# A change to a kernel

A Trainium2 kernel in raw Bass. Each change is traced through the code before it is run; then its result is given, and at the end why.

## The inputs

From the reference program:

~~~python
D_MODEL = 1024
BATCH = 1
SEQ = 128
DEPTH = 1
DEC_BATCH = 1
DEC_SEQ = 512
PAST_LEN = 128
GRID_W = 64
POOL_WIDTH = 512
POOL_GROUPS = 4
POOL_GROUP_DIM = POOL_WIDTH // POOL_GROUPS
POOL_WINDOWS = (2, 4, 8, 16)
N_RET_HEADS = 4
RET_DK = 128
RET_DV = 256
RET_QK_WIDTH = N_RET_HEADS * RET_DK
RET_V_WIDTH = N_RET_HEADS * RET_DV
IN_WIDTH = POOL_WIDTH + 2 * RET_QK_WIDTH + 2 * RET_V_WIDTH
RET_CHUNK = 128
N_BRANCHES = 2
N_EXPERTS = 16
EXPERT_FF = 2816
EC_CAPACITY_FACTOR = 2
ROPE_BASE = 10000.0
EPS = 1e-6
kernel_name = "hybrid_pool_retention_ec_moe_diffusion_step"
_drawn_inputs = setup_inputs
def setup_inputs(seed: int = 0) -> dict:
    key = jax.random.key(seed)
    ks = jax.random.split(key, 26)
    f32 = jnp.float32
    nrm = lambda k, shape, s: jax.random.normal(k, shape, f32) * s
    gamma0 = 1.0 - 2.0 ** (-5.0 - np.arange(N_RET_HEADS, dtype=np.float32))
    decay_init = jnp.asarray(np.log(-np.log(gamma0)).astype(np.float32))
    return {
        "x_prompt": nrm(ks[0], (BATCH, SEQ, D_MODEL), 1.0),
        "x_sample": nrm(ks[1], (DEC_BATCH, DEC_SEQ, D_MODEL), 1.0),
        "c": nrm(ks[2], (DEC_BATCH, D_MODEL), 1.0),
        "state_ret": nrm(ks[3], (DEC_BATCH, DEPTH, 2, N_RET_HEADS, RET_DK, RET_DV), 1.0),
        "c_ctx": nrm(ks[4], (D_MODEL,), 1.0),
        "w_ada": nrm(ks[5], (DEPTH, D_MODEL, 6 * D_MODEL), 0.5 * D_MODEL ** -0.5),
        "b_ada": nrm(ks[6], (DEPTH, 6 * D_MODEL), 0.02),
        "norm1_g": 1.0 + nrm(ks[7], (DEPTH, D_MODEL), 0.02),
        "w_in": nrm(ks[8], (DEPTH, D_MODEL, IN_WIDTH), D_MODEL ** -0.5),
        "w_pool": nrm(ks[9], (DEPTH, POOL_GROUPS, POOL_GROUP_DIM, POOL_GROUP_DIM), POOL_GROUP_DIM ** -0.5),
        "pool_scale": 1.0 + nrm(ks[10], (DEPTH, POOL_WIDTH), 0.02),
        "w_pool_out": nrm(ks[11], (DEPTH, POOL_WIDTH, D_MODEL), POOL_WIDTH ** -0.5),
        "ret_decay": decay_init[None, None, :] + nrm(ks[12], (DEPTH, 2, N_RET_HEADS), 0.05),
        "ret_gn_g": 1.0 + nrm(ks[13], (DEPTH, RET_V_WIDTH), 0.02),
        "w_ret_out": nrm(ks[14], (DEPTH, RET_V_WIDTH, D_MODEL), RET_V_WIDTH ** -0.5),
        "w_branch_gate": nrm(ks[15], (DEPTH, D_MODEL, N_BRANCHES * D_MODEL), D_MODEL ** -0.5),
        "b_branch_gate": nrm(ks[16], (DEPTH, N_BRANCHES * D_MODEL), 0.02),
        "w_out": nrm(ks[17], (DEPTH, D_MODEL, D_MODEL), D_MODEL ** -0.5),
        "norm2_g": 1.0 + nrm(ks[18], (DEPTH, D_MODEL), 0.02),
        "w_router": nrm(ks[19], (DEPTH, D_MODEL, N_EXPERTS), D_MODEL ** -0.5),
        "w_exp_gate": nrm(ks[20], (DEPTH, N_EXPERTS, D_MODEL, EXPERT_FF), D_MODEL ** -0.5),
        "w_exp_up": nrm(ks[21], (DEPTH, N_EXPERTS, D_MODEL, EXPERT_FF), D_MODEL ** -0.5),
        "w_exp_down": nrm(ks[22], (DEPTH, N_EXPERTS, EXPERT_FF, D_MODEL), EXPERT_FF ** -0.5),
        "final_norm_g": 1.0 + nrm(ks[23], (D_MODEL,), 0.02),
    }
def setup_inputs(seed=0):
    import zlib
    import numpy as np
    out = dict(_drawn_inputs(seed))
    spreads = {}
    factors = {'pool_scale': 8.0,
     'ret_gn_g': 8.0,
     'b_branch_gate': 8.0,
     'norm2_g': 8.0,
     'final_norm_g': 2.907}
    for name, (base, spread) in spreads.items():
        noise = np.random.default_rng([zlib.crc32(name.encode()), seed]).standard_normal(out[name].shape)
        drawn = base * np.exp(spread * noise) if base else spread * noise
        out[name] = __import__('jax').numpy.asarray(drawn.astype(out[name].dtype))
    for name, factor in factors.items():
        out[name] = (out[name] * factor).astype(out[name].dtype)
    return out
~~~

## The kernel

This version passes the check below. Parts that the changes do not touch are left out, as marked.

~~~python
import numpy as np
import concourse.bass as bass
from concourse import mybir
from contextlib import ExitStack
F32 = mybir.dt.float32
F32R = mybir.dt.float32r
I32 = mybir.dt.int32
U32 = mybir.dt.uint32
ALU = mybir.AluOpType
ACT = mybir.ActivationFunctionType
AX = mybir.AxisListType
P = 128
D = 1024
KT = D // P
L_S, L_P = 512, 128
NS = L_S // P
NT = NS + 1
T = L_S + L_P
# ... lines 19 to 21 left out
H = 4
DK = 128
DV = 256
# ... lines 25 to 29 left out
EPS = 1e-6
WB = 2048
RAW_T = 3
SPLIT_T = 2
PIECES = 8
WHOLE = 12
ORDER = (4, 0, 1, 2, 3)
# ... lines 37 to 40 left out
FH = FF // 2
CHUNKS = ((0, 512), (512, 1024), (1024, FH))
EB = 2 * FH
# ... lines 44 to 46 left out
SPLIT_E = 3
DOWN_AT, DOWN_N = (0, 3, 6, 9), (3, 3, 3, 2)
# ... lines 49 to 51 left out
C_ID, C_DPL, C_DMI, C_QF, C_QB, C_KP, C_COS, C_SIN, C_EDGE, C_END = (
    0, 128, 256, 384, 512, 640, 642, 642 + 512, 642 + 1024, 642 + 1024 + 64)
def shape_tables():
# ... lines 55 to 76 left out
            t[:, C_EDGE + 16 * g + e] = w / min(w, e + w // 2)
            t[:, C_EDGE + 16 * g + 8 + e] = w / min(w, 8 - e + w // 2)
# ... lines 79 to 109 stand in the diff
        if b[0] != "wo":
            engine = "act" if b[0] in ("g", "u", "sr", "sp") else "dve"
            n = 4 if b[0] == "po" else 2
# ... lines 113 to 117 left out
    for kind in ("q", "k"):
# ... lines 119 to 124 left out
    for lt in ORDER:
# ... lines 126 to 131 left out
class Plan:
    def __init__(self, units, banks):
        self.at = {u: i for i, (u, _) in enumerate(units)}
        self.engine = [e for _, e in units]
# ... lines 136 to 139 left out
    def full(self, u):
        return self.at[u] + 1
    def previous(self, u):
        i = self.at[u] - len(self.banks)
# ... lines 144 to 149 stand in the diff
ACC = Plan(acc_units(), (0, 1, 2, 3, 4))
LAST_IN = {ACC.banks[i % 5]: i for i in range(ACC.n - 5, ACC.n)}
# ... lines 152 to 154 left out
TR = Plan(tr_units(), (5, 6))
def build(nc, x_prompt, x_sample, c, state_ret, c_ctx, w_ada, b_ada, norm1_g, w_in, w_pool, pool_scale,
# ... lines 157 to 159 left out
    with ctx:
        base = 16512
        def at(name, offset, shape, dt=F32):
            return nc.alloc_sbuf_tensor_at(name, shape, dt, offset=base + offset)
        A, X, CC, RT, HT, M0 = 0, 45056, 65536, 116736, 141312, 174080
        act_hi, act_lo = at("act_hi", A, [P, KT, T], F32R), at("act_lo", A + 20480, [P, KT, T], F32R)
# ... lines 166 to 170 left out
        x_sq = at("x_sq", CC + 16384, [P, D])
        xn = at("xn", CC + 22528, [P, 2, D])
        xn_t = at("xn_t", CC + 30720, [P, KT, T])
# ... lines 174 to 184 stand in the diff
        sig_p = at("sig_p", CC + 20480, [P, KT, T])
        raw_t = at("raw_t", RT, [P, RAW_T, WB])
        wt_hi, wt_lo = at("wt_hi", HT, [P, SPLIT_T, WB], F32R), at("wt_lo", HT + 16384, [P, SPLIT_T, WB], F32R)
        place = [M0]
        def misc(name, shape, dt=F32, alias=None):
            size = int(np.prod(shape[1:])) * 4
            size += -size % 32
            if alias is not None:
                return at(name, alias, shape, dt)
            place[0] += size
            return at(name, place[0] - size, shape, dt)
# ... lines 196 to 199 left out
        cols = misc("cols", [P, N_VEC])
        n1g, n2g, gng, pscale, bbg, bada = (cols[:, a:b] for a, b in (
# ... lines 202 to 208 stand in the diff
        cdec = misc("cdec", [P, 2, H])
        kpow = misc("kpow", [P, 2])
        edge = misc("edge", [P, 4, 16])
        mv = misc("mv", [P, NT, 2])
        small = misc("small", [P, 64])
# ... lines 214 to 220 left out
        mask = misc("mask", [P, H, P])
        qfp, qbp = misc("qfp", [P, H, P]), misc("qbp", [P, H, P])
        qk_raw = misc("qk_raw", [P, 2, 256])
        kf, kb = misc("kf", [P, NT, P]), misc("kb", [P, NT, P])
# ... lines 225 to 233 stand in the diff
        rtmp = at("rtmp", dead + 6912, [P, 2, HALF])
        g1_b = at("g1_b", dead + 9472, [P, 2, D])
        gs2_b = at("gs2_b", dead + 17664, [P, 2, D])
        adar = at("adar", dead + 25856, [96, P])
        assert dead + 25856 + 512 <= 229344 - base
        raw_e = [at("raw_e0", CC, [P, PER * EB]), at("raw_e1", A, [P, PER * EB])]
# ... lines 240 to 245 stand in the diff
        r_tmp = [at("r_tmp0", CC + 49152, [P, 512]), at("r_tmp1", dead + 4096, [P, 512])]
        x2_sq = at("x2_sq", RT, [P, D])
# ... lines 248 to 278 left out
        s_cond, s_const, s_decay, s_s0 = sem("s_cond"), sem("s_const"), sem("s_decay"), [sem("s_s0a"), sem("s_s0b")]
        s_pow = sem("s_pow")
        w_landed = [sem(f"w_landed{i}") for i in range(RAW_T)]
        w_hi_done, w_lo_done, ada_done = sem("w_hi_done"), sem("w_lo_done"), sem("ada_done")
        acc_full = sem("acc_full")
        acc_read = {"act": sem("acc_read_act"), "dve": sem("acc_read_dve")}
        tr_full = sem("tr_full")
        tr_read = {"act": sem("tr_read_act"), "dve": sem("tr_read_dve")}
        s_scond, s_ada0, s_ada, s_gs = sem("s_scond"), sem("s_ada0"), sem("s_ada"), sem("s_gs")
# ... lines 288 to 293 left out
        wq_hi_done, wq_lo_done, qk_used = sem("wq_hi_done"), sem("wq_lo_done"), sem("qk_used")
        s_rope = sem("s_rope")
        s_exp, s_lgam, s_marg, s_tab = sem("s_exp"), sem("s_lgam"), sem("s_marg"), sem("s_tab")
        s_kdec, s_qdec = sem("s_kdec"), sem("s_qdec")
        s_state, s_outst, s_stdma = sem("s_state"), sem("s_outst"), sem("s_stdma")
        s_mv, s_osq, s_on = sem("s_mv"), sem("s_osq"), sem("s_on")
# ... lines 300 to 305 left out
        dve_step, act_step = sem("dve_step"), sem("act_step")
# ... lines 307 to 337 left out
        def raw(n):
            return raw_t[:, (n - PIECES) % RAW_T, :]
# ... lines 340 to 418 left out
        def _(pool):
# ... lines 420 to 433 left out
            ):
                pool.dma_start(dst, src).then_inc(s_const, 16)
                n_const += 1
# ... lines 437 to 448 stand in the diff
            def decayed_k(h):
# ... lines 450 to 456 stand in the diff
            start_states(0)
            start_states(1)
            decayed_k(0)
# ... lines 460 to 467 stand in the diff
                                            ALU.mult).then_inc(s_qdec, 1)
                if 1 <= h < H - 1:
# ... lines 470 to 476 stand in the diff
            pool.dma_start(ada_dram, adar[:]).then_inc(s_adaw, 16)
            pool.wait_ge(s_adaw, 16)
            def ada_row(param, cond_i):
                return ada_dram.rearrange("(j s) p -> s j p", s=2)[cond_i:cond_i + 1, 8 * param:8 * param + 8, :]
            for cnd in range(2):
                pool.dma_start(g1_b[:, cnd, :].rearrange("p (j q) -> p j q", j=8),
                               ada_row(2, cnd).to_broadcast([P, 8, P])).then_inc(s_bc, 16)
                pool.dma_start(gs2_b[:, cnd, :].rearrange("p (j q) -> p j q", j=8),
                               ada_row(4, cnd).to_broadcast([P, 8, P])).then_inc(s_bc, 16)
            steps = 0
# ... lines 487 to 578 left out
        def qk_t(kind, lt, tr):
            src = tr(("t", kind, lt))
            dst = (q_t if kind == "q" else k_t)[:, :, lt * P:(lt + 1) * P]
            nc.scalar.activation(dst, src[:, :].rearrange("p (a b) -> p a b", a=H), ACT.Copy).then_inc(tr_read["act"], 1)
        def on_t(h, tr):
            for lt in range(NT):
                src = tr(("on", h, lt))
                nc.scalar.activation(o_t[:, 2 * h:2 * h + 2, lt * P:(lt + 1) * P],
                                     src[:, 0:256].rearrange("p (a b) -> p a b", a=2), ACT.Copy)\
                  .then_inc(tr_read["act"], 1)
        @block.scalar
        def _(act):
            steps = [0]
            def tick(ins):
                steps[0] += 1
                ins.then_inc(act_step, 1)
                act.wait_ge(act_step, steps[0])
            load_vectors(act, 0, 8)
            def split(m):
# ... lines 598 to 626 stand in the diff
            nc.scalar.activation(small[:, 47:48], small[:, 46:47], ACT.Silu).then_inc(s_scond, 1)
            nc.scalar.activation(scond[:], tr(("vec", 0, 0))[:, 0:16].rearrange("p (a b) -> p a b", a=2), ACT.Silu)\
              .then_inc(tr_read["act"], 1)
            act.wait_ge(tr_read["act"], 1)
            nc.scalar.activation(sc_hl[:, 0:2, :], scond[:], ACT.Copy).then_inc(s_scond, 1)
            nc.scalar.activation(small[:, 47:48], small[:, 46:47], ACT.Sqrt).then_inc(s_scond, 1)
            def square(lt):
# ... lines 634 to 638 left out
                nc.scalar.activation(small[:, 16 + lt:17 + lt], small[:, lt:lt + 1], ACT.Sqrt, bias=small[:, 46:47],
                                     scale=1.0 / D).then_inc(s_sqrt, 1)
# ... lines 641 to 662 left out
            def ada_row(b):
                nc.scalar.activation(ada_row_sb[:, b % 2, :], acc(("ada", b, 0))[0:4, 0:256], ACT.Copy)\
                  .then_inc(acc_read["act"], 1)
# ... lines 666 to 705 left out
            def qk_out(kind, lt):
                src = acc((kind, lt))[:, :]
                if kind == "k":
                    act.wait_ge(s_rope, lt + 1)
                nc.scalar.activation(qk_in[:, lt, :], src, ACT.Copy, scale=1.0 if kind == "q" else DK ** -0.5)\
# ... lines 711 to 746 stand in the diff
                kind, i = BLOCKS[m]
                if kind == "wo":
# ... lines 749 to 867 left out
            def root(lt):
                act.wait_ge(act_step, NT + lt + 1)
                nc.scalar.activation(small[:, 16 + lt:17 + lt], small[:, lt:lt + 1], ACT.Sqrt, bias=small[:, 46:47],
                                     scale=1.0 / D).then_inc(s_sqrt, 1)
# ... lines 872 to 879 left out
        def _(dve):
            steps = [0]
            def tick(ins):
                steps[0] += 1
                ins.then_inc(dve_step, 1)
                dve.wait_ge(dve_step, steps[0])
            def split(m):
# ... lines 887 to 908 stand in the diff
                for h in range(H):
                    nc.vector.scalar_tensor_tensor(out=mask[:, h, :], in0=pows[:, 1, :], scalar=lgam[:, 1, h:h + 1],
                                                   in1=mask[:, h, :], op0=ALU.mult, op1=ALU.add).then_inc(s_marg, 1)
            nc.vector.memset(small[:, 46:47], EPS).then_inc(s_eps, 1)
# ... lines 913 to 915 left out
            nc.vector.tensor_tensor(sc_hl[:, 2:4, :], scond[:], sc_hl[:, 0:2, :].bitcast(F32), ALU.subtract).then_inc(s_scond, 1)
# ... lines 917 to 996 left out
            def rotate(s):
# ... lines 998 to 1016 left out
                nc.vector.tensor_tensor(d2, r2, cos_t[:, lt, :].unsqueeze(1).to_broadcast([P, H, DK]), ALU.mult)\
                  .then_inc(dve_step, 1)
                nc.vector.tensor_tensor(tmp[:, :, :, 0], r4[:, :, :, 1], s4[:, :, 0].unsqueeze(1).to_broadcast([P, H, 64]),
                                        ALU.mult).then_inc(dve_step, 1)
                nc.vector.tensor_tensor(tmp[:, :, :, 1], r4[:, :, :, 0], s4[:, :, 1].unsqueeze(1).to_broadcast([P, H, 64]),
                                        ALU.mult).then_inc(dve_step, 1)
                steps[0] += 3
                dve.wait_ge(dve_step, steps[0])
                nc.vector.tensor_tensor(dst, dst, rope_tmp[:], ALU.add).then_inc(s_rope, 1)
# ... lines 1026 to 1089 stand in the diff
                                         bada[:, 16:48].unsqueeze(2).to_broadcast([P, 32, 2]), ALU.add))
            tick(nc.vector.tensor_tensor(ada_t[:, 16:48, :], ada_t[:, 16:48, :], hl[:, :, 2:4], ALU.add))
# ... lines 1092 to 1298 left out
        def _(pe):
            mm = nc.tensor.matmul
            def acc(u):
                before = ACC.previous(u)
                if before:
                    pe.wait_ge(acc_read[before[0]], before[1])
                return bank[ACC.bank(u)]
            def tr(u):
                before = TR.previous(u)
                if before:
                    pe.wait_ge(tr_read[before[0]], before[1])
                return bank[TR.bank(u)]
            def transpose(dst, src):
                n = src.shape[0]
                return nc.tensor.transpose(dst, src, ident[0:n, 0:n])
# ... lines 1314 to 1328 stand in the diff
                for j in range(2):
                    c0 = 32 + 4 * (2 * b + j - 16)
                    ins = transpose(ada_ps[:, c0:c0 + 4], ada_row_sb[:, b % 2, j * P:(j + 1) * P])
                if b == 23:
                    ins.then_inc(ada_done, 1)
            def three(out, pairs, count):
                i = 0
                for a, b in pairs:
# ... lines 1337 to 1361 stand in the diff
                        o = acc(b + (cc, f))[:, 0:HALF]
                        fs = slice(f * HALF, (f + 1) * HALF)
# ... lines 1364 to 1369 stand in the diff
            pe.wait_ge(s_warm0, 1)
            warm_up(WARM[0])
            pe.wait_ge(s_cond, 16 * 3)
            transpose(tr(("vec", 0, 0))[:, 0:16], cond_rows[:]).then_inc(tr_full, 1)
# ... lines 1374 to 1474 left out
            def qk_transpose(kind, lt):
                pe.wait_ge(s_rope, lt + 1 + (NT if kind == "k" else 0))
                o = tr(("t", kind, lt))
                for a in range(H):
                    src = (q_rope[:, lt % 2, :] if kind == "q" else k_n[:, lt, :])[:, a * P:(a + 1) * P]
                    ins = transpose(o[:, a * P:(a + 1) * P], src)
                ins.then_inc(tr_full, 1)
            o = [None] * NT
            for n, i in enumerate(QK_ORDER[1]):
                for lt in range(NT):
# ... lines 1485 to 1489 left out
                    if n == 3:
                        ins.then_inc(acc_full, 1)
                    elif lt == NS:
# ... lines 1493 to 1500 stand in the diff
                    o = tr(("on", h, lt))
# ... lines 1502 to 1539 stand in the diff
                if b == ("ro", 0):
                    pe.wait_ge(s_glo, 16)
# ... lines 1542 to 1550 left out
                hi, lo = {"ro": (ret_hi, ret_lo), "po": (py_hi, py_lo)}.get(kind, (act_hi, act_lo))
# ... lines 1552 to 1712 left out
H_UNITS = ([(0, 0, L_S, 1), (1, 0, L_S, 2), (0, L_S, T, 3), (1, L_S, T, 4)]
# ... lines 1714 to 1722 left out
LAST_UNIT = {b: max(ACC.full(u) for u in ACC.at if u[:2] == b and len(u) > 2) for b in BLOCKS[WHOLE:] if b[0] != "wo"}
ACC_UNITS = [u for u, _ in acc_units()]
ACT_READ = _counts(acc_units(), "act")
# ... lines 1726 to 1732 stand in the diff
DVE_READ_RO = DVE_READ["ro", 3, 1, 1]
TR_READ_ON = [TR_ACT["on", h, NT - 1] for h in range(H)]
# ... lines 1735 to 1739 left out
def kernel(**inputs):
# ... lines 1741 to 1744 left out
    for name in _INS:
        a = np.ascontiguousarray(inputs[name])
        arrays[f"in_{name}_dram"] = a
        args.append(nc.dram_tensor(f"in_{name}_dram", a.shape, mybir.dt.from_np(a.dtype), kind="ExternalInput").ap())
    arrays["tables_dram"] = shape_tables()
    args.append(nc.dram_tensor("tables_dram", (P, C_END), F32, kind="ExternalInput").ap())
    for i, shape in enumerate(_OUTS):
        args.append(nc.dram_tensor(f"out_{i}_dram", shape, F32, kind="ExternalOutput").ap())
# ... lines 1753 to 1755 left out
~~~

## The check

Each version is built for the chip and then run in the instruction-level simulator with its race detector on. The run must end, and the outputs must be finite and agree with the reference within bounds. A version can fail by a data race, a semaphore race, a deadlock, NaN or inf, wrong values, a read of memory that it has not written, or a refusal by the build. The simulator fills memory that was never written with NaN and refuses most reads of bytes that still belong to an earlier tile.

## Change 1, to the kernel above

~~~diff
--- before.py
+++ after.py
@@ -79,31 +79,45 @@
     return t
 def trunk_blocks():
     ada = [("ada", b) for b in range(8, 24)]
-    return ([("a1", i) for i in range(PIECES)] + [("qk", i) for i in range(4)] + [("v", b) for b in range(4)] + ada
+    heads = ([("v", 0), ("v", 1)] + ada[:5] + [("v", 2)] + ada[5:9] + [("v", 3)] + ada[9:])
+    return ([("a1", i) for i in range(PIECES)] + [("qk", i) for i in range(4)] + heads
             + [("g", b) for b in range(4)] + [("u", 0), ("u", 1)] + [("sr", b) for b in range(4)]
             + [("ro", b) for b in range(4)] + [("sp", b) for b in range(4)] + [("po", 0), ("po", 1)]
             + [("wo", b) for b in range(4)])
 BLOCKS = trunk_blocks()
 INDEX = {b: n for n, b in enumerate(BLOCKS)}
-V = BLOCKS[12:16]
 BRANCH = BLOCKS[32:]
+def wt_slots():
+    out = {INDEX["v", 0]: 1}
+    out.update({INDEX["v", i]: 2 for i in range(1, 4)})
+    out.update({INDEX["ada", b]: b % 2 for b in range(8, 24)})
+    out.update({m: m % 2 for m in range(32, INDEX["po", 1] + 1)})
+    return out
+SLOT = wt_slots()
+USED_BEFORE = {m: max((n for n in SLOT if n < m and SLOT[n] == SLOT[m]), default=None) for m in SLOT}
+def head_steps(h):
+    a, b, c, d = (("ada", 8 + 4 * h + j) for j in range(4))
+    if h == H - 1:
+        return [a, ("o", 0), b, ("o", 1), c, ("o", 2), ("on", h - 1), d]
+    v = [("v", lt) for lt in range(NT)]
+    on = [("on", h - 1)] if h else []
+    return [v[0], a, v[1], b] + on + [v[2], ("o", 0), v[3], c, v[4], ("o", 1), ("o", 2), d]
 def acc_units():
     out = []
     out += [(("a1", c), "act") for c in range(4)]
     for kind in ("q", "k"):
         out += [((kind, lt), "act") for lt in range(NT)]
-    for b in V:
-        out += [(b + (lt,), "act") for lt in range(NT)]
+    out += [(("v", 0, lt), "act") for lt in range(NT)]
     for h in range(H):
-        out += [(("kvf", h, lt), "state") for lt in (0, 1, 2)] + [(("kvb", h, lt), "state") for lt in (3, 2, 1)]
-        out += [(("kvf", h, 4), "dve"), (("kvb", h, 4), "dve")]
-        for lt in range(NT + 1):
-            if lt < NT:
-                out.append((("sc", h, lt), "dve"))
-            if lt:
-                out.append((("o", h, lt - 1), "act"))
-            if lt < 4:
-                out.append((("ada", 8 + 4 * h + lt, 0), "act"))
+        out += [(("sc", h, u), "dve") for u in range(2)]
+        out += [(("kv", h, j), "state" if j < 3 else "dve") for j in range(4)]
+        for step in head_steps(h):
+            if step[0] == "v":
+                out.append((("v", h + 1, step[1]), "act"))
+            elif step[0] == "o":
+                out.append((("o", h, step[1]), "act"))
+            elif step[0] == "ada":
+                out.append((step + (0,), "act"))
     for b in BRANCH:
         if b == ("sp", 0):
             out += [(("pg", g, f), "product") for g in range(4) for f in range(2)]
@@ -144,6 +158,8 @@
         if i < 0:
             return None
         n = sum(e == self.engine[i] for e in self.engine[:i + 1])
+        if self.engine[i] == "state":
+            n *= 2
         if self.engine[i] == "product":
             n += 16
         return self.engine[i], n
@@ -174,11 +190,13 @@
         a1_row = at("a1_row", CC + 8192, [4, 2 * D])
         qk_in = at("qk_in", X + 4096, [P, NT, H * DK])
         q_rope = at("q_rope", X + 14336, [P, 2, H * DK])
-        probs = at("probs", A + 40960, [P, 2, P])
+        probs = at("probs", A + 40960, [P, NT, P])
+        pows = at("pows", X + 2048, [P, 4, P])
         rope_tmp = at("rope_tmp", X, [P, H * DK])
         q_t, k_t = at("q_t", CC, [P, H, T]), at("k_t", CC + 10240, [P, H, T])
         k_n = at("k_n", CC + 20480, [P, NT, H * DK])
-        v_n = at("v_n", CC + 30720, [P, NT, H * DV])
+        v_n = at("v_n", CC + 30720, [P, 2, NT, DV])
+        wv_hi, wv_lo = at("wv_hi", CC + 40960, [P, WB], F32R), at("wv_lo", X + 10240, [P, WB], F32R)
         ret_hi, ret_lo = at("ret_hi", CC, [P, KT, T], F32R), at("ret_lo", CC + 20480, [P, KT, T], F32R)
         pooled = at("pooled", CC + 40960, [P, 4, T])
         py_hi, py_lo = at("py_hi", CC, [P, 4, T], F32R), at("py_lo", CC + 10240, [P, 4, T], F32R)
@@ -202,7 +220,7 @@
             (16, 24), (24, 32), (32, 40), (40, 44), (44, 60), (60, 108)))
         scond = misc("scond", [P, 2, KT])
         sc_hl = misc("sc_hl", [P, 4, KT], F32R)
-        ada_row_sb = at("ada_row_sb", A + 41984, [4, 2, 256])
+        ada_row_sb = at("ada_row_sb", X + 18432, [4, 2, 256])
         gs1 = misc("gs1", [P, KT, 2])
         lgam = misc("lgam", [P, 2, H])
         kdec = misc("kdec", [P, 2, H])
@@ -225,9 +243,8 @@
         qf, qb = misc("qf", [P, NS, P]), misc("qb", [P, NS, P])
         s0 = misc("s0", [P, 2, 2, DV])
         states = misc("states", [P, 6, DV])
-        o_raw = place[0]
-        pows = misc("pows", [P, 4, P], alias=o_raw)
         o_raw = misc("o_raw", [P, NT, DV])
+        stats = misc("stats", [P, NT, 6])
         assert base + place[0] <= 229344, place[0]
         pool_a = at("pool_a", dead, [P, 2, 544])
         gtmp = at("gtmp", dead + 4352, [P, 2, HALF])
@@ -240,6 +257,12 @@
         SP0 = CC + 45056
         we_hi = [at(f"we_hi{i}", SP0 + o, [P, EB], F32R) for i, o in enumerate((0, 22528, 45056))]
         we_lo = [at(f"we_lo{i}", o, [P, EB], F32R) for i, o in enumerate((SP0 + 11264, SP0 + 33792, X))]
+        def wt(m, wide, extra, out):
+            return out[m - INDEX["wo", 0]] if m >= INDEX["wo", 0] else extra[:] if SLOT[m] == 2 else wide[:, SLOT[m], :]
+        def hi_of(m):
+            return wt(m, wt_hi, wv_hi, wo_hi)
+        def lo_of(m):
+            return wt(m, wt_lo, wv_lo, wo_lo)
         wo_hi = [wt_hi[:, 0, :], wt_hi[:, 1, :], at("wo_hi2", CC, [P, WB], F32R)[:], at("wo_hi3", CC + 40960, [P, WB], F32R)[:]]
         wo_lo = [wt_lo[:, 0, :], wt_lo[:, 1, :], at("wo_lo2", CC + 8192, [P, WB], F32R)[:],
                  at("wo_lo3", CC + 24576, [P, WB], F32R)[:]]
@@ -437,12 +460,12 @@
             assert n_const == N_CONST
             pool.dma_start(lgam[:].rearrange("p a b -> p (a b)"),
                            ret_decay[0:1].rearrange("a d h -> a (d h)").to_broadcast([P, 2 * H])).then_inc(s_decay, 16)
+            pool.dma_start(pows[:].rearrange("p a b -> p (a b)"), tables[:, C_DPL:C_DPL + 512]).then_inc(s_pow, 16)
+            pool.wait_ge(s_tab, 2)
             pool.wait_ge(acc_full, ACC.full(("k", NT - 1)))
-            pool.dma_start(pows[:].rearrange("p a b -> p (a b)"), tables[:, C_DPL:C_DPL + 512]).then_inc(s_pow, 16)
-            pool.wait_ge(s_tab, 10)
             def start_states(h):
                 if h >= 2:
-                    pool.wait_ge(acc_full, ACC.full(("o", h - 2, 4)))
+                    pool.wait_ge(acc_full, ACC.full(("o", h - 2, 2)))
                     pool.wait_ge(s_state, 6 * (h - 1))
                 for d in range(2):
                     pool.dma_start(s0[:, h % 2, d, :], state_ret[0, 0, d, h]).then_inc(s_s0[h % 2], 16)
@@ -450,7 +473,7 @@
                 if h == 0:
                     pool.wait_ge(s_rope, 2 * NT)
                 else:
-                    pool.wait_ge(acc_full, ACC.full(("kvb", h - 1, 4)))
+                    pool.wait_ge(acc_full, ACC.full(("kv", h - 1, 3)))
                 ks = k_n[:, :, h * DK:(h + 1) * DK]
                 nc.gpsimd.tensor_scalar(kf[:], ks, kdec[:, 0, h:h + 1], None, ALU.mult).then_inc(s_kdec, 1)
                 nc.gpsimd.tensor_scalar(kb[:], ks, kdec[:, 1, h:h + 1], None, ALU.mult).then_inc(s_kdec, 1)
@@ -460,8 +483,9 @@
             for h in range(H):
                 if h == 0:
                     pool.wait_ge(tr_read["act"], TR_ACT["t", "k", NT - 1])
+                    pool.wait_ge(s_tab, 10)
                 else:
-                    pool.wait_ge(acc_full, ACC.full(("o", h - 1, 4)))
+                    pool.wait_ge(acc_full, ACC.full(("o", h - 1, 2)))
                 qs = q_t[:, h, 0:L_S].rearrange("p (a b) -> p a b", a=NS)
                 for dst, tab in ((qf, qfp), (qb, qbp)):
                     nc.gpsimd.tensor_tensor(dst[:], qs, tab[:, h, :].unsqueeze(1).to_broadcast([P, NS, P]),
@@ -470,7 +494,7 @@
                     start_states(h + 1)
                 if h + 1 < H:
                     decayed_k(h + 1)
-                pool.wait_ge(acc_read["dve"], DVE_READ["kvb", h, 4])
+                pool.wait_ge(acc_read["dve"], DVE_READ["kv", h, 3])
                 for d in range(2):
                     pool.dma_start(new_state[0, 0, d, h], qk_raw[:, d, :]).then_inc(s_stdma, 16)
             pool.wait_ge(s_adar, 1)
@@ -598,29 +622,35 @@
                 if m >= len(BLOCKS):
                     return
                 act.wait_ge(*landed(m))
-                if m < WHOLE + SPLIT_T:
-                    act.wait_ge(qk_used, m - WHOLE + 1)
+                if m == INDEX["v", 0]:
+                    act.wait_ge(qk_used, 2)
+                elif m == INDEX["v", 1]:
+                    act.wait_ge(s_rope, 2 * NT)
+                elif m == INDEX["ada", 8]:
+                    act.wait_ge(qk_used, 1)
+                elif m <= INDEX["po", 1]:
+                    act.wait_ge(acc_full, LAST_UNIT[BLOCKS[USED_BEFORE[m]]])
                 else:
                     act.wait_ge(acc_full, LAST_UNIT[BLOCKS[min(m - SPLIT_T, INDEX["po", 1])]])
-                dst = wo_hi[m - INDEX["wo", 0]] if m >= INDEX["wo", 0] else wt_hi[:, m % SPLIT_T, :]
-                nc.scalar.activation(dst, raw(m), ACT.Copy).then_inc(w_hi_done, 1)
+                nc.scalar.activation(hi_of(m), raw(m), ACT.Copy).then_inc(w_hi_done, 1)
             def acc(u):
                 act.wait_ge(acc_full, ACC.full(u))
                 return bank[ACC.bank(u)]
             def tr(u):
                 act.wait_ge(tr_full, TR.full(u))
                 return bank[TR.bank(u)]
-            def decay_tables():
+            def decay_steps():
                 act.wait_ge(s_decay, 16)
                 nc.scalar.activation(lgam[:], lgam[:], ACT.Exp).then_inc(s_exp, 1)
-                act.wait_ge(s_lgam, 1)
+                act.wait_ge(s_lgam, 3)
+                nc.scalar.activation(kdec[:], kdec[:], ACT.Exp).then_inc(s_tab, 1)
+                nc.scalar.activation(cdec[:], lgam[:], ACT.Exp, scale=float(P)).then_inc(s_tab, 1)
+            def decay_tables():
                 act.wait_ge(s_pow, 16)
+                act.wait_ge(acc_full, ACC.full(("k", NT - 1)))
                 for h in range(H):
                     nc.scalar.activation(qfp[:, h, :], pows[:, 2, :], ACT.Exp, scale=lgam[:, 0, h:h + 1]).then_inc(s_tab, 1)
                     nc.scalar.activation(qbp[:, h, :], pows[:, 3, :], ACT.Exp, scale=lgam[:, 1, h:h + 1]).then_inc(s_tab, 1)
-                act.wait_ge(s_lgam, 3)
-                nc.scalar.activation(kdec[:], kdec[:], ACT.Exp).then_inc(s_tab, 1)
-                nc.scalar.activation(cdec[:], lgam[:], ACT.Exp, scale=float(P)).then_inc(s_tab, 1)
                 act.wait_ge(s_marg, 2 * H)
                 nc.scalar.activation(mask[:], mask[:], ACT.Exp).then_inc(s_tab, 1)
             act.wait_ge(s_eps, 1)
@@ -711,36 +741,50 @@
                   .then_inc(acc_read["act"], 1)
             for lt in range(NT):
                 qk_out("q", lt)
-            split(WHOLE)
+            decay_steps()
             for lt in range(NT):
                 qk_t("q", lt, tr)
-            split(WHOLE + 1)
+            split(INDEX["v", 0])
+            split_ahead = [INDEX["v", 0]]
+            def split_next():
+                split_ahead[0] += 1
+                split(split_ahead[0])
             for lt in range(NT):
                 qk_out("k", lt)
-            for i in range(4):
-                if i:
-                    split(WHOLE + i + 1)
-                if i == 1:
-                    decay_tables()
-                for lt in range(NT):
-                    nc.scalar.activation(v_n[:, lt, i * 256:(i + 1) * 256], acc(("v", i, lt))[:, 0:256], ACT.Copy)\
-                      .then_inc(acc_read["act"], 1)
-                    if i == 0:
-                        qk_t("k", lt, tr)
+            def v_out(i, lt):
+                nc.scalar.activation(v_n[:, i % 2, lt, :], acc(("v", i, lt))[:, 0:DV], ACT.Copy).then_inc(acc_read["act"], 1)
+            def o_out(h, u):
+                n = 2 if u < 2 else 1
+                src = acc(("o", h, u))[:, 0:n * DV].rearrange("p (a b) -> p a b", a=n)
+                if u == 0 and h:
+                    act.wait_ge(tr_full, TR.full(("on", h - 1, NT - 1)))
+                nc.scalar.activation(o_raw[:, 2 * u:2 * u + n, :], src, ACT.Copy).then_inc(acc_read["act"], 1)
+            for lt in range(2):
+                v_out(0, lt)
+                qk_t("k", lt, tr)
+            decay_tables()
+            for lt in range(2, NT):
+                v_out(0, lt)
+                qk_t("k", lt, tr)
+            split_next()
+            split_next()
             for h in range(H):
-                for lt in range(NT + 1):
-                    if lt:
-                        src = acc(("o", h, lt - 1))[:, 0:DV]
-                        if lt == 1 and h:
-                            act.wait_ge(tr_full, TR.full(("on", h - 1, NT - 1)))
-                        nc.scalar.activation(o_raw[:, lt - 1, :], src, ACT.Copy).then_inc(acc_read["act"], 1)
-                    if lt < 4:
-                        split(INDEX["ada", 8 + 4 * h + lt] + 1)
-                        ada_row(8 + 4 * h + lt)
-                    if lt == 0 and h:
-                        on_t(h - 1, tr)
+                split_next()
+                for kind, i in head_steps(h):
+                    if kind == "v":
+                        v_out(h + 1, i)
+                        if i == NT - 1 and h + 2 < H:
+                            split_next()
+                    elif kind == "o":
+                        o_out(h, i)
+                    elif kind == "on":
+                        on_t(i, tr)
+                    else:
+                        ada_row(i)
+                        if i % 4 < 3:
+                            split_next()
                 act.wait_ge(s_mv, h + 1)
-                nc.scalar.activation(small[:, 40:45], small[:, 32:37], ACT.Sqrt).then_inc(s_osq, 1)
+                nc.scalar.activation(small[:, 40:45], mv[:, :, 1], ACT.Sqrt, bias=small[:, 46:47]).then_inc(s_osq, 1)
             act.wait_ge(s_stdma, 16 * 2 * H)
             q = 0
             for m in range(32, 52):
@@ -887,22 +931,22 @@
                 if m >= len(BLOCKS):
                     return
                 dve.wait_ge(w_hi_done, m - WHOLE + 1)
-                j = m - INDEX["wo", 0]
-                lo, hi = (wo_lo[j], wo_hi[j]) if j >= 0 else (wt_lo[:, m % SPLIT_T, :], wt_hi[:, m % SPLIT_T, :])
-                nc.vector.tensor_tensor(lo, raw(m), hi.bitcast(F32), ALU.subtract).then_inc(w_lo_done, 1)
+                nc.vector.tensor_tensor(lo_of(m), raw(m), hi_of(m).bitcast(F32), ALU.subtract).then_inc(w_lo_done, 1)
             def acc(u):
                 dve.wait_ge(acc_full, ACC.full(u))
                 return bank[ACC.bank(u)]
             def tr(u):
                 dve.wait_ge(tr_full, TR.full(u))
                 return bank[TR.bank(u)]
-            def decay_tables():
+            def decay_steps():
                 dve.wait_ge(s_exp, 1)
                 nc.vector.tensor_scalar(lgam[:], lgam[:], -1.0, None, ALU.mult).then_inc(s_lgam, 1)
                 dve.wait_ge(s_lgam, 1)
-                dve.wait_ge(s_pow, 16)
                 for d in range(2):
                     nc.vector.tensor_scalar(kdec[:, d, :], lgam[:, d, :], kpow[:, d:d + 1], None, ALU.mult).then_inc(s_lgam, 1)
+            def decay_tables():
+                dve.wait_ge(s_pow, 16)
+                dve.wait_ge(acc_full, ACC.full(("k", NT - 1)))
                 for h in range(H):
                     nc.vector.tensor_scalar(mask[:, h, :], pows[:, 0, :], lgam[:, 0, h:h + 1], None, ALU.mult).then_inc(s_marg, 1)
                 dve.wait_ge(s_marg, H)
@@ -1026,64 +1070,75 @@
             dve.wait_ge(s_const, 16 * N_CONST)
             for lt in range(NT):
                 rotate(lt)
-            split(WHOLE)
-            split(WHOLE + 1)
+                if lt == 1:
+                    decay_steps()
+            split(INDEX["v", 0])
+            split_ahead = [INDEX["v", 0]]
+            def split_next():
+                split_ahead[0] += 1
+                split(split_ahead[0])
             for lt in range(NT):
                 rotate(NT + lt)
-            for i in range(1, 4):
-                split(WHOLE + i + 1)
-                if i == 1:
+                if lt == 2:
                     decay_tables()
+            split_next()
+            split_next()
             dve.wait_ge(s_tab, 11)
-            n_probs = 0
+            def decayed_scores(h):
+                src = acc(("sc", h, 0))[:, :].rearrange("p (a b) -> p a b", a=NS)
+                nc.vector.tensor_tensor(probs[:, 0:NS, :], src, mask[:, h, :].unsqueeze(1).to_broadcast([P, NS, P]), ALU.mult)\
+                  .then_inc(acc_read["dve"], 1)
+                nc.vector.tensor_tensor(probs[:, NS, :], acc(("sc", h, 1))[:, 0:P], mask[:, h, :], ALU.mult)\
+                  .then_inc(acc_read["dve"], 1)
             def scan(h):
-                n_state = 6 * h
-                for u in [("kvf", h, lt) for lt in (0, 1, 2)] + [("kvb", h, lt) for lt in (3, 2, 1)]:
-                    d = int(u[0] == "kvb")
-                    i = 3 - u[2] if d else u[2]
-                    if i == 0:
-                        dve.wait_ge(s_s0[h % 2], 32 * (h // 2 + 1))
-                        before = s0[:, h % 2, d, :]
-                    else:
-                        dve.wait_ge(s_state, n_state)
-                        before = states[:, 3 * d + i - 1, :]
-                    src = acc(u)[:, 0:DV]
-                    nc.vector.scalar_tensor_tensor(out=states[:, 3 * d + i, :], in0=before, scalar=cdec[:, d, h:h + 1],
-                                                   in1=src, op0=ALU.mult, op1=ALU.add).then_inc(s_state, 1)
-                    n_state += 1
-                for d, name in ((0, "kvf"), (1, "kvb")):
-                    if h:
-                        dve.wait_ge(s_stdma, 16 * (2 * h))
-                    src = acc((name, h, 4))[:, 0:DV]
-                    nc.vector.tensor_copy(qk_raw[:, d, :], src).then_inc(acc_read["dve"], 1)
-            def moments(h, lt):
-                dve.wait_ge(acc_read["act"], ACT_READ_O[h, lt])
-                tick(nc.vector.bn_stats(small[:, 52:58], o_raw[:, lt, :]))
-                tick(nc.vector.bn_aggr(mv[:, lt, :], small[:, 52:58]))
-            scan(0)
-            for h in range(H):
-                for lt in range(NT):
-                    src = acc(("sc", h, lt))[:, 0:P]
-                    if n_probs >= 2:
-                        ph, pl = divmod(n_probs - 2, NT)
-                        dve.wait_ge(acc_full, ACC.full(("o", ph, pl)))
-                    nc.vector.tensor_tensor(probs[:, n_probs % 2, :], src, mask[:, h, :], ALU.mult)\
-                      .then_inc(acc_read["dve"], 1)
-                    n_probs += 1
-                    if lt < 4:
-                        split(INDEX["ada", 8 + 4 * h + lt] + 1)
-                    if lt >= 2:
-                        moments(h, lt - 2)
-                moments(h, NT - 2)
-                if h + 1 < H:
-                    scan(h + 1)
-                moments(h, NT - 1)
-                nc.vector.tensor_scalar(small[:, 32:37], mv[:, :, 1], EPS, None, ALU.add).then_inc(s_mv, 1)
+                dve.wait_ge(s_s0[h % 2], 32 * (h // 2 + 1))
+                for j in range(3):
+                    src = acc(("kv", h, j))
+                    if j:
+                        dve.wait_ge(s_state, 6 * h + 2 * j)
+                    for d in range(2):
+                        before = states[:, 3 * d + j - 1, :] if j else s0[:, h % 2, d, :]
+                        nc.vector.scalar_tensor_tensor(out=states[:, 3 * d + j, :], in0=before, scalar=cdec[:, d, h:h + 1],
+                                                       in1=src[:, d * DV:(d + 1) * DV], op0=ALU.mult, op1=ALU.add)\
+                          .then_inc(s_state, 1)
+                if h:
+                    dve.wait_ge(s_stdma, 16 * (2 * h))
+                src = acc(("kv", h, 3))
+                nc.vector.tensor_copy(qk_raw[:], src[:, :].rearrange("p (a b) -> p a b", a=2)).then_inc(acc_read["dve"], 1)
+            def moments(h, u):
+                tiles = range(2 * u, min(2 * u + 2, NT))
+                dve.wait_ge(acc_read["act"], ACT_READ["o", h, u])
+                for lt in tiles:
+                    steps[0] += 1
+                    nc.vector.bn_stats(stats[:, lt, :], o_raw[:, lt, :]).then_inc(dve_step, 1)
+                dve.wait_ge(dve_step, steps[0])
+                for lt in tiles:
+                    done = s_mv
+                    if u < 2:
+                        steps[0] += 1
+                        done = dve_step
+                    nc.vector.bn_aggr(mv[:, lt, :], stats[:, lt, :]).then_inc(done, 1)
+            def group_norm(h):
+                dve.wait_ge(dve_step, steps[0])
                 dve.wait_ge(s_osq, h + 1)
                 tick(nc.vector.reciprocal(small[:, 24:29], small[:, 40:45]))
                 for lt in range(NT):
                     nc.vector.tensor_scalar(o_raw[:, lt, :], o_raw[:, lt, :], mv[:, lt, 0:1], small[:, 24 + lt:25 + lt],
                                             ALU.subtract, ALU.mult).then_inc(s_on, 1)
+            for h in range(H):
+                decayed_scores(h)
+                scan(h)
+                for kind, i in head_steps(h):
+                    if kind == "o":
+                        moments(h, i)
+                    elif kind == "ada" and i % 4 == 0:
+                        split_next()
+                        split_next()
+                    elif kind == "ada" and i % 4 < 3:
+                        split_next()
+                    elif kind == "v" and i == NT - 1 and h + 2 < H:
+                        split_next()
+                group_norm(h)
             dve.wait_ge(ada_done, 3)
             hl = ada_ps[:, 32:160].rearrange("p (a b) -> p a b", b=4)
             tick(nc.vector.tensor_tensor(ada_t[:, 16:48, :], hl[:, :, 0:2],
@@ -1314,15 +1369,15 @@
             def ada(b):
                 n = INDEX["ada", b]
                 pe.wait_ge(w_lo_done, n - WHOLE + 1)
-                wh = wt_hi[:, n % SPLIT_T, :].rearrange("p (k f) -> p k f", k=KT)
-                wl = wt_lo[:, n % SPLIT_T, :].rearrange("p (k f) -> p k f", k=KT)
+                wh = hi_of(n).rearrange("p (k f) -> p k f", k=KT)
+                wl = lo_of(n).rearrange("p (k f) -> p k f", k=KT)
                 o = acc(("ada", b, 0))
                 for k in range(KT):
                     mm(o[0:4, 0:256], sc_hl[:, :, k], wh[:, k, :], start=k == 0, stop=False, skip_group_check=True)
                     ins = mm(o[0:2, 0:256], sc_hl[:, 0:2, k], wl[:, k, :], start=False, stop=k == KT - 1,
                              skip_group_check=True)
                 ins.then_inc(acc_full, 1)
-                if b % 8:
+                if b > 8:
                     ada_channels(b - 1)
             def ada_channels(b):
                 pe.wait_ge(acc_read["act"], ACT_READ["ada", b, 0])
@@ -1337,25 +1392,21 @@
                     ins = mm(out, a, b, start=i == 0, stop=i == count - 1)
                     i += 1
                 return ins
-            def by_tokens(b, hi, lo, after=None):
-                m = INDEX[b]
+            def v_unit(i, lt):
+                m = INDEX["v", i]
                 pe.wait_ge(w_lo_done, m - WHOLE + 1)
-                wh = wt_hi[:, m % SPLIT_T, :].rearrange("p (k f) -> p k f", k=KT)
-                wl = wt_lo[:, m % SPLIT_T, :].rearrange("p (k f) -> p k f", k=KT)
-                for lt in range(NT):
-                    o = acc(b + (lt,))[:, 0:256]
-                    sl = slice(lt * P, (lt + 1) * P)
-                    pairs = [pr for k in range(KT) for pr in ((hi[:, k, sl], wh[:, k, :]), (lo[:, k, sl], wh[:, k, :]),
-                                                               (hi[:, k, sl], wl[:, k, :]))]
-                    three(o, pairs, 3 * KT).then_inc(acc_full, 1)
-                    if after:
-                        after(lt)
-                return m
+                wh = hi_of(m).rearrange("p (k f) -> p k f", k=KT)
+                wl = lo_of(m).rearrange("p (k f) -> p k f", k=KT)
+                o = acc(("v", i, lt))[:, 0:DV]
+                sl = slice(lt * P, (lt + 1) * P)
+                pairs = [pr for k in range(KT) for pr in ((act_hi[:, k, sl], wh[:, k, :]), (act_lo[:, k, sl], wh[:, k, :]),
+                                                           (act_hi[:, k, sl], wl[:, k, :]))]
+                three(o, pairs, 3 * KT).then_inc(acc_full, 1)
             def by_channels(b, hi, lo, kts, width):
                 m = INDEX[b]
                 pe.wait_ge(w_lo_done, m - WHOLE + 1)
-                wh = wt_hi[:, m % SPLIT_T, :].rearrange("p (k f) -> p k f", k=kts)
-                wl = wt_lo[:, m % SPLIT_T, :].rearrange("p (k f) -> p k f", k=kts)
+                wh = hi_of(m).rearrange("p (k f) -> p k f", k=kts)
+                wl = lo_of(m).rearrange("p (k f) -> p k f", k=kts)
                 for cc in range(width // P):
                     cs = slice(cc * P, (cc + 1) * P)
                     for f in range(2):
@@ -1364,6 +1415,8 @@
                         pairs = [pr for k in range(kts) for pr in (
                             (wh[:, k, cs], hi[:, k, fs]), (wh[:, k, cs], lo[:, k, fs]), (wl[:, k, cs], hi[:, k, fs]))]
                         three(o, pairs, 3 * kts).then_inc(acc_full, 1)
+                        if b == ("g", 0) and cc == 0 and f == 1:
+                            ada_channels(23)
             def warm_up(n):
                 for i in range(n):
                     mm(bank[ACC.bank(("q", 0))][:, 0:P], warm_t[:], warm_t[:], start=True, stop=True)
@@ -1493,8 +1546,9 @@
                         ins.then_inc(qk_used, 1)
                     if n == 1:
                         qk_transpose("q", lt)
-            for i in range(4):
-                by_tokens(("v", i), act_hi, act_lo, (lambda lt: qk_transpose("k", lt)) if i == 0 else None)
+            for lt in range(NT):
+                v_unit(0, lt)
+                qk_transpose("k", lt)
             def on_transpose(h):
                 for lt in range(NT):
                     pe.wait_ge(s_on, NT * h + lt + 1)
@@ -1502,38 +1556,48 @@
                     for a in range(2):
                         ins = transpose(o[:, a * P:(a + 1) * P], o_raw[:, lt, a * P:(a + 1) * P])
                     ins.then_inc(tr_full, 1)
-            pe.wait_ge(acc_read["act"], ACT_READ["v", 3, NT - 1])
+            def scores(h):
+                for u, tiles in enumerate((range(NS), (NS,))):
+                    o = acc(("sc", h, u))
+                    for n, lt in enumerate(tiles):
+                        sl = slice(lt * P, (lt + 1) * P)
+                        ins = mm(o[:, n * P:(n + 1) * P], k_t[:, h, sl], q_t[:, h, sl], start=True, stop=True)
+                    ins.then_inc(acc_full, 1)
+            def chunk_states(h):
+                pe.wait_ge(s_kdec, 2 * h + 2)
+                pe.wait_ge(acc_read["act"], ACT_READ["v", h, NT - 1])
+                for j in range(4):
+                    o = acc(("kv", h, j))
+                    for d, lt in enumerate((j, 3 - j) if j < 3 else (NS, NS)):
+                        ins = mm(o[:, d * DV:(d + 1) * DV], (kf, kb)[d][:, lt, :], v_n[:, h % 2, lt, :], start=True, stop=True)
+                    ins.then_inc(acc_full, 1)
+            def outputs(h, u):
+                if u == 0:
+                    pe.wait_ge(s_qdec, 2 * h + 2)
+                    pe.wait_ge(s_state, 6 * h + 6)
+                    pe.wait_ge(acc_read["dve"], DVE_READ["sc", h, 1])
+                bank_u = acc(("o", h, u))
+                for t in range(2 * u, min(2 * u + 2, NT)):
+                    o = bank_u[:, t % 2 * DV:(t % 2 + 1) * DV]
+                    ins = mm(o, probs[:, t, :], v_n[:, h % 2, t, :], start=True, stop=t == NS)
+                    if t < NS:
+                        mm(o, qf[:, t, :], s0[:, h % 2, 0, :] if t == 0 else states[:, t - 1, :], start=False, stop=False)
+                        ins = mm(o, qb[:, t, :], s0[:, h % 2, 1, :] if t == 3 else states[:, 3 + 2 - t, :],
+                                 start=False, stop=True)
+                ins.then_inc(acc_full, 1)
             pe.wait_ge(tr_read["act"], TR_ACT["t", "k", NT - 1])
-            pe.wait_ge(s_ada0, 2)
             for h in range(H):
-                pe.wait_ge(s_kdec, 2 * h + 2)
-                for u in [("kvf", h, lt) for lt in (0, 1, 2)] + [("kvb", h, lt) for lt in (3, 2, 1)] + [("kvf", h, 4), ("kvb", h, 4)]:
-                    lt = u[2]
-                    k = (kb if u[0] == "kvb" else kf)[:, lt, :]
-                    o = acc(u)[:, 0:DV]
-                    mm(o, k, v_n[:, lt, h * DV:(h + 1) * DV], start=True, stop=True).then_inc(acc_full, 1)
-                pe.wait_ge(s_qdec, 2 * h + 2)
-                pe.wait_ge(s_state, 6 * h + 6)
-                for lt in range(NT + 1):
-                    if lt < NT:
-                        sl = slice(lt * P, (lt + 1) * P)
-                        mm(acc(("sc", h, lt))[:, 0:P], k_t[:, h, sl], q_t[:, h, sl], start=True, stop=True).then_inc(acc_full, 1)
-                    if lt:
-                        t = lt - 1
-                        o = acc(("o", h, t))[:, 0:DV]
-                        pe.wait_ge(acc_read["dve"], DVE_READ["sc", h, t])
-                        ins = mm(o, probs[:, (NT * h + t) % 2, :], v_n[:, t, h * DV:(h + 1) * DV], start=True, stop=t == NS)
-                        if t < NS:
-                            mm(o, qf[:, t, :], s0[:, h % 2, 0, :] if t == 0 else states[:, t - 1, :], start=False, stop=False)
-                            ins = mm(o, qb[:, t, :], s0[:, h % 2, 1, :] if t == 3 else states[:, 3 + 2 - t, :],
-                                     start=False, stop=True)
-                        ins.then_inc(acc_full, 1)
-                    if lt < 4:
-                        ada(8 + 4 * h + lt)
-                    if lt == 0 and h:
-                        on_transpose(h - 1)
-                if h % 2:
-                    ada_channels(11 + 4 * h)
+                scores(h)
+                chunk_states(h)
+                for kind, i in head_steps(h):
+                    if kind == "v":
+                        v_unit(h + 1, i)
+                    elif kind == "o":
+                        outputs(h, i)
+                    elif kind == "on":
+                        on_transpose(i)
+                    else:
+                        ada(i)
             for m in range(32, 52):
                 b = BLOCKS[m]
                 kind, i = b
@@ -1726,7 +1790,6 @@
 DVE_READ = _counts(acc_units(), "dve")
 TR_ACT = _counts(tr_units(), "act")
 ACT_READ_U = [ACT_READ["u", g // 2, g % 2, 1] for g in range(4)]
-ACT_READ_O = {(h, lt): ACT_READ["o", h, lt] for h in range(H) for lt in range(NT)}
 ACT_READ_G = [ACT_READ["g", z // 4, z // 2 % 2, z % 2] for z in range(16)]
 ACT_READ_SR = ACT_READ["sr", 3, 1, 1]
 ACT_READ_SP = ACT_READ["sp", 3, 1, 1]
~~~

### Trace

1. The diff, hunk by hunk.
   - `trunk_blocks` interleaves v and ada blocks. `wt_slots`/`USED_BEFORE` assign weight slots 0, 1 and a third, 2. `head_steps` orders each head. `acc_units` merges scores, kv and o units.
   - `Plan.previous` doubles the "state" counts.
   - `probs` grows to 5 tiles. `pows` moves to X+2048, `v_n` keeps two heads, `wv_hi`/`wv_lo` are new, and `ada_row_sb` moves to X+18432.
   - `stats` is added, and `pows` no longer aliases `o_raw`. `wt`, `hi_of` and `lo_of` are added.
   - Pool: the `pows` DMA is issued earlier, `s_tab` waits are split into 2 and 10, and unit names change.
   - Scalar: new split waits, `decay_steps` taken out of `decay_tables`, and a new head loop with `v_out` and `o_out`.
   - Vector: paired scores, scan and moments, then `group_norm`.
   - Tensor: `v_unit`, `scores`, `chunk_states` and `outputs`; `ada_channels(23)` goes into g0.
   - `ACT_READ_O` is removed.

2. Block indices and splits. v0=12, v1=13, ada8..12=14..18, v2=19, ada13..16=20..23, v3=24, ada17..23=25..31, g0=32. Do the two split streams agree? ScalarE splits 12, then 13 and 14. Heads 0 to 3 add 1+1+3=5, 5, 4 and 4, giving 19, 24, 28 and 32. VectorE does 12, 13 and 14, then per head 2+1+1 plus one after the last v where `h + 2 < H`: 5, 5, 4, 4. Both end at 32, so g0 is split before the branch loop.

3. Slots. v0 takes slot 1 with `qk_used` 2, and ada8 takes slot 0 with `qk_used` 1, the pairing that blocks 13 and 12 had. For ada9 (15, slot 1), `USED_BEFORE` is 12, so it waits `LAST_UNIT["v", 0]`. v2 waits v1's last unit through slot 2. Reuse of the slots is ordered.

4. `wv_lo` spans X+10240..18432, over `qk_in` tiles 3 and 4 and `q_rope`. Can a rotation still be reading? ScalarE's split of v1 waits `s_rope` 2*NT after it has taken every q transpose, and VectorE's lo write waits for `w_hi_done`. Closed by `act.wait_ge(s_rope, 2 * NT)`. `ada_row_sb`, at X+18432..20480, starts where `q_rope` ends.

5. Tables. `s_tab` now receives kdec and cdec first (2), then eight q tables (10), then the mask (11). Pool waits 2 before `decayed_k` and 10 before it uses qfp/qbp. ScalarE makes all the increments in one stream. `lgam` is negated at `s_lgam` 1, and ScalarE's wait for 3 covers that. Those reads are ordered.

6. `pows` at X+2048: the DMA is now issued before the wait on `("k", NT - 1)`. Who else holds X+2048..4096 earlier? The declarations at lines 166 to 170 and Pool's lines 420 to 433 are left out, so this stays open.

7. State units. `kv` j<3 is "state", with two `s_state` increments each, so `n *= 2` gives 2, 4, 6 for head 0, and the next heads continue at 8. VectorE's wait `6 * h + 2 * j` matches. Two matmuls share a bank on disjoint columns with `start=True` each, and neither is accumulated onto later. In `outputs` the two tiles of a bank run one after the other, so the second start clears bits of a group that is already finished; as the Trainium skill's PSUM page says, it clears bits and not data. Sound.

8. Moments. `bn_aggr` of tiles 0..3 counts on `dve_step`, waited in the next `moments`. Tile 4 counts on `s_mv`, one per head, which ScalarE waits as `h + 1`. `s_osq` orders the read back. The values are ordered.

9. `o_raw` reuse: `o_out(h, 0)` for h>0 waits `tr_full >= TR.full(("on", h - 1, NT - 1))` before overwriting `o_raw`. For h=1, 2, `head_steps` returns v0, a, v1, b, on, v2, o0, ... PE's `on_transpose(h - 1)` comes before `outputs(h, 0)`, and ScalarE runs `on_t(h - 1)` before `o_out(h, 0)`. The wait is met.

10. For h=3 the list is `[a, ("o", 0), b, ("o", 1), c, ("o", 2), ("on", h - 1), d]`, so o0 stands before on 2. What does ScalarE do there? It splits block 29, runs `ada_row(20)` and one split, then enters `o_out(3, 0)`. It first waits for the o unit, which PE can supply. Then `if u == 0 and h:` makes it wait for `tr_full` to cover all five transposes of head 2.

11. Can PE reach those transposes while ScalarE stands there? PE's order is ada(20), outputs(3,0), ada(21), outputs(3,1), ada(22), outputs(3,2), `on_transpose(2)`, ada(23). Head 3's acc units, counted from sc0=0, are kv3=5, ada20=6, o0=7, ada21=8, o1=9, ada22=10 and o2=11. With five banks, ada21 follows kv1, o1 follows kv2 and ada22 follows kv3, all read by VectorE, so PE gets through those matmuls.

12. At the end of ada(22), `if b > 8: ada_channels(b - 1)` runs `ada_channels(21)`, which opens with `pe.wait_ge(acc_read["act"], ACT_READ["ada", 21, 0])`. That count includes o0 and ada21. ScalarE reads those only after the wait of step 10, in one in-order stream. PE therefore waits on ScalarE, and ScalarE waits on `on_transpose(2)`, which lies further along PE's stream.

13. Could an earlier transpose raise `tr_full` high enough? The only call for head 2 is that `on_transpose(i)` with i=2, and each of its tiles adds one. PE's plan counts the unit as `at + 1`, so the five increments are needed. Even past `ada_channels(21)`, transpose tile 2 would need ScalarE to have read tile 0 from one of the two banks (5, 6), and `on_t(2)` also comes after `o_out(3, 0)` on ScalarE. The cycle closes twice, on every schedule.

14. VectorE does not break it: `moments(3, 0)` waits for `acc_read["act"]` at o0. Its g0 split needs `w_hi_done` from a later ScalarE step.

15. Ranking: the head-3 cycle is certain and independent of timing. The `pows` placement of step 6 is only an open possibility resting on lines left out. The forecast is a run that stops in head 3, with PE, ScalarE and VectorE waiting on one another.

Verdict before the run: it deadlocks (chance of passing: 4 in 100).

### Result

The version deadlocked.

~~~text
DeadlockException: Deadlock detected!
simulate(): machine quiescent with 27 timeline(s) still parked — deadlock:
  core 0 I-1144: parked on SemWait { wait: SyncWait { sync_type: semaphore, id: 120, ant_name: Some("tr_full"), wait_mode: sem_ge_imm, wait_value: Some(37), wait_reg: None }, receive_overhead_ns: 8 }
  core 0 I-2200: parked on SemWait { wait: SyncWait { sync_type: semaphore, id: 118, ant_name: Some("acc_read_act"), wait_mode: sem_ge_imm, wait_value: Some(57), wait_reg: None }, receive_overhead_ns: 7 }
  core 0 I-243: parked on SemWait { wait: SyncWait { sync_type: semaphore, id: 115, ant_name: Some("w_lo_done"), wait_mode: sem_ge_imm, wait_value: Some(20), wait_reg: None }, receive_overhead_ns: 0 }
[cut]
~~~

## Trying a fix

Steps 10 to 13 found it. `tr_full` at 37 is, by its place, ScalarE's wait in `o_out(3, 0)`; `acc_read_act` at 57 counts head 3's o0, so it is VectorE's `moments(3, 0)`; `w_lo_done` at 20 is block 31, likely a loader's wait. The last head must transpose before o0.

~~~diff
--- before.py
+++ after.py
@@ -99,5 +99,5 @@
     a, b, c, d = (("ada", 8 + 4 * h + j) for j in range(4))
     if h == H - 1:
-        return [a, ("o", 0), b, ("o", 1), c, ("o", 2), ("on", h - 1), d]
+        return [a, ("on", h - 1), ("o", 0), b, ("o", 1), c, ("o", 2), d]
     v = [("v", lt) for lt in range(NT)]
     on = [("on", h - 1)] if h else []
~~~

PE issues `on_transpose(2)` before `outputs(3, 0)`, and ScalarE drains it with `on_t(2)` before `o_out(3, 0)`, so `tr_full` can reach 37. `s_on` is already 15 by then, from `group_norm(2)`. `acc_units` skips "on", so no accumulator count, bank or address moves. What remains is the unseen tail after head 3 and the placements in `X` that rest on left-out lines; the first run reached head 3 without a reported race, which favours them. Chance of passing: 88 in 100.

The patched version passed the check.

The pass confirms that head 3 and the left-out tail run to the end with correct values; the patched version was not run on a chip. The patch cures the fault and keeps the whole change except the late place of head 2's transposes. Heads 1 and 2 already list "on" before o0, so nothing else needs mending. The `X` placements and the loader reading rest on left-out lines.

## Why change 1 failed

The rule comes from the code: two in-order streams deadlock when each waits for a step that the other has listed after its own wait. Before the change, ScalarE ran `on_t(h - 1)` and PE ran `on_transpose(h - 1)` at `lt == 0`, ahead of that head's first o read at `lt == 1`, for head 3 as well. These are semaphore waits, so a chip would hang too (not run).

The trace in hindsight. The forecast was right. Steps 10 to 13 decided it, and the unit places in step 11 (o0=7, ada21=8, ada22=10) recount correctly. Step 15's "PE, ScalarE and VectorE waiting on one another" is false: neither PE nor ScalarE waits for VectorE at that point, so the cycle has two members and VectorE stands behind ScalarE, as step 14 showed. Step 6 rested on left-out lines; the patched version keeps the same early `pows` load and passed, so the check found no fault there. `tr_units` is not fully printed, so 37 cannot be rederived. `_counts` is not printed either, but the "act" units of the printed `acc_units` up to head 3's o0 number 57. PE's own wait, for ada21's read, is not among the printed lines of the message and follows from the code.

To carry over. When a change reorders steps in a list that several in-order engines walk, check for each wait on a later-listed step's semaphore, in the special-cased last iteration too, whether its producer can be reached without the waiting engine going on.
